# A change to a kernel

A Trainium2 kernel in raw Bass. Each change is traced through the code before it is run; then its result is given, and at the end why.

## The inputs

From the reference program:

~~~python
D_MODEL = 1024
BATCH = 1
SEQ = 512
DEPTH = 1
D_MIX = D_MODEL
ATT_HEADS = 8
ATT_KV_HEADS = 2
ATT_HEAD_DIM = 64
WINDOW = 128
ATT_BLOCK = 128
GLA_HEADS = 4
GLA_DK = 64
GLA_DV = 128
GLA_GATE_RANK = 16
GLA_TAU = 16.0
GLA_CHUNK = 64
PEER_HEADS = 8
PEER_QDIM = 256
N_KEYS = 128
N_EXPERTS = N_KEYS * N_KEYS
PEER_TOPK = 16
PEER_BLOCK = 128
NORM_EPS = 1e-6
ATT_Q_W = ATT_HEADS * ATT_HEAD_DIM
ATT_KV_W = ATT_KV_HEADS * ATT_HEAD_DIM
GLA_QK_W = GLA_HEADS * GLA_DK
GLA_V_W = GLA_HEADS * GLA_DV
IN_SIZES = (ATT_Q_W, ATT_KV_W, ATT_KV_W, GLA_QK_W, GLA_QK_W, GLA_V_W, GLA_V_W, GLA_GATE_RANK)
IN_WIDTH = sum(IN_SIZES)
CHUNK = 64
Q_BLOCK = 128
EPS = 1e-6
D_FF = 2816
N_MOD = 9
MLA_HEADS = 8
MLA_Q_RANK = 768
MLA_KV_RANK = 256
MLA_NOPE = 128
MLA_ROPE = 64
MLA_V = 128
ROPE_THETA = 10000.0
GDN_HEADS = 8
GDN_DK = 128
GDN_DV = 128
CONV_W = 4
N_BRANCH = 2
D_IN = sum(IN_SPLITS)
_drawn_inputs = setup_inputs
def setup_inputs(seed=0):
    out = dict(first_inputs(seed))
    for name, value in second_inputs(seed + 1).items():
        if name != "x":
            out[name + "_2"] = value
    return out
def setup_inputs(seed=0):
    import zlib
    import numpy as np
    out = dict(_drawn_inputs(seed))
    spreads = {}
    factors = {'b_ada': 3.802,
     'norm1_w': 8.0,
     'attn_sinks': 64.0,
     'gla_gate_bias': 8.0,
     'gla_norm_w': 8.0,
     'norm2_w': 8.0,
     'peer_wq': 3.906,
     'peer_subkeys': 3.896,
     'peer_u': 4.333,
     'peer_v': 3.869,
     'final_norm_w': 2.813,
     'b_ada_2': 7.28,
     'g_ffn1_2': 7.25,
     'g_mix_2': 6.02,
     'g_q_lat_2': 8.0,
     'w_uq_2': 3.418,
     'g_kv_lat_2': 8.0,
     'g_gdn_out_2': 8.0,
     'g_ffn2_2': 7.564}
    for name, (base, spread) in spreads.items():
        noise = np.random.default_rng([zlib.crc32(name.encode()), seed]).standard_normal(out[name].shape)
        drawn = base * np.exp(spread * noise) if base else spread * noise
        out[name] = __import__('jax').numpy.asarray(drawn.astype(out[name].dtype))
    for name, factor in factors.items():
        out[name] = (out[name] * factor).astype(out[name].dtype)
    return out
~~~

## The kernel

This version passes the check below. Parts that the changes do not touch are left out, as marked.

~~~python
import numpy as np
import concourse.bass as bass
from concourse import mybir
from contextlib import ExitStack
from itertools import chain
F32 = mybir.dt.float32
F32R = mybir.dt.float32r
U32 = mybir.dt.uint32
ALU = mybir.AluOpType
ACT = mybir.ActivationFunctionType
AX = mybir.AxisListType
MUL, ADD, SUB, MAX, MIN, EQ = ALU.mult, ALU.add, ALU.subtract, ALU.max, ALU.min, ALU.is_equal
# ... lines 13 to 24 left out
def columns(spec):
    at, out = 0, {}
# ... lines 27 to 32 left out
class Marks:
    def __init__(self, sem, step=1):
        self.sem, self.step, self.n, self.at, self.past, self.counting = sem, step, 0, {}, {}, True
    def begin(self, counting):
        self.n, self.past, self.counting = 0, {}, counting
    def then_inc(self, ins, *keys):
        ins.then_inc(self.sem, self.step)
        self.n += self.step
        for k in keys:
            self.at[k] = self.n
        return self.n
    def mark(self, key):
        self.at[key] = self.n
    def wait_ge(self, e, key):
        if isinstance(key, int):
            v = key
        else:
            v = self.at.get(key, 0) if self.counting else self.at[key]
        if v > self.past.get(id(e), 0):
            e.wait_ge(self.sem, v)
            self.past[id(e)] = v
# ... lines 54 to 69 left out
def build(nc, a, out, upto="end"):
# ... lines 71 to 74 left out
    PE, V, A, G = Marks(sem("pe_done")), Marks(sem("dve_done")), Marks(sem("act_done")), Marks(sem("pool_done"))
    engines = (PE, V, A, G)
    dmas = []
    def slot(name):
        m = Marks(sem(name), 16)
        dmas.append(m)
        return m
    class Phase:
        def __init__(self, tag):
            self.tag, self.stack = tag, ExitStack()
        def t(self, name, n, dt=F32, k=None):
            ap = self.stack.enter_context(nc.sbuf_tensor(f"{self.tag}_{name}", [128, n], dt))[:, :]
            return ap if k is None else ap.rearrange("p (k t) -> p k t", k=k)
        def parts(self, name, k=8):
            return self.t(name + "h", k * 512, F32R, k=k), self.t(name + "l", k * 512, F32R, k=k)
        def end(self):
            self.stack.close()
# ... lines 92 to 94 left out
    def behind(e, tag):
        for m in engines:
            m.wait_ge(e, ("end", tag))
# ... lines 98 to 101 left out
    ps_t = nc.alloc_psum_tensor("ps", [128, 8, 512], F32)
# ... lines 103 to 111 left out
    def vec(name):
        o, n = VCOL[name]
        return vec_t[:, o:o + n]
    def ps(b, k=1):
        return ps_t[:, b, :] if k == 1 else ps_t[:, b:b + k, :].rearrange("p b t -> p (b t)")
# ... lines 117 to 120 left out
    ident, ones, iota, reset = con("ident"), con("ones"), con("iota"), con("reset")
# ... lines 122 to 126 left out
    W_raw = sb("W", NR * 1024)
# ... lines 128 to 130 left out
    def weight(name, blk, n, kind):
        i = len(tiles)
        tiles.append((name, blk, n, kind))
        if kind == "split" and i not in own:
            split_of[i] = len(split_of)
        return i
    def w_raw(i):
        return W_raw[:, (i % NR) * 1024:(i % NR) * 1024 + tiles[i][2]]
# ... lines 139 to 141 left out
            if tiles[i - NR][3] == "plain":
# ... lines 143 to 148 left out
    def w_landed(e, i):
        w_slot[i % NR].wait_ge(e, ("w", i))
    def w_parts(i):
        if i in own:
            return own[i]
        s = split_of[i] % NS
        return W_h[:, s * 1024:s * 1024 + tiles[i][2]], W_l[:, s * 1024:s * 1024 + tiles[i][2]]
    tile_of = {}
    def w_hi(e, i):
        w_landed(e, i)
        if i not in own:
            s = split_of[i]
            tile_of[s] = i
            if s >= NS:
                PE.wait_ge(e, ("w", tile_of[s - NS]))
        A.then_inc(e.activation(w_parts(i)[0], w_raw(i), ACT.Copy), ("w_hi", i))
    lo_on_pool = set()
    def w_split(e, i):
        (G if i in lo_on_pool else V).wait_ge(e, ("w", i))
    def w_lo(e, i):
        hi, lo = w_parts(i)
        A.wait_ge(e, ("w_hi", i))
        (G if i in lo_on_pool else V).then_inc(e.tensor_tensor(lo, w_raw(i), hi.bitcast(F32), SUB), ("w", i))
    def pe_three(e, o, i, n, m, rhs, k0, nk, *keys):
        w_split(e, i)
        hi, lo = (w.rearrange("p (k m) -> p k m", k=n) for w in w_parts(i))
        for j in range(n):
            k = k0 + j
            e.matmul(o[0:m, :], hi[:, j, :], rhs[0][:, k, :], start=k == 0, stop=False)
            e.matmul(o[0:m, :], hi[:, j, :], rhs[1][:, k, :], start=False, stop=False)
            ins = e.matmul(o[0:m, :], lo[:, j, :], rhs[0][:, k, :], start=False, stop=k == nk - 1)
        PE.then_inc(ins, ("w", i), *keys)
    def pe_plain(e, o, i, n, m, rhs, *keys):
        w_landed(e, i)
        w = w_raw(i).rearrange("p (k m) -> p k m", k=n)
        for k in range(n):
            ins = e.matmul(o[0:m, :], w[:, k, :], rhs[:, k, :], start=k == 0, stop=k == n - 1)
        PE.then_inc(ins, ("w", i), *keys)
    R16 = tiny(16)
    R4 = R16[:, 0:12]
    mod1, mod2 = tiny(48), tiny(72)
    cs1, cs2 = tiny(8), tiny(8)
    eps1, eps2 = tiny(1), tiny(1)
    def mac(e, acc, w, cs, k):
        if k == 0:
# ... lines 194 to 209 stand in the diff
                s = n % self.nw
                if n >= self.nw:
# ... lines 212 to 222 stand in the diff
                cs = cs1 if self.groups[i][0] == 1 else cs2
                V.then_inc(mac(e, self.acc[:, i % self.na, :], self.W[:, s, :], cs, n % 8), (self.tag, "mac", n))
        def pe(self, e, i):
# ... lines 226 to 236 stand in the diff
            self.adds = [k for k in range(1, 8) if k not in order]
        def square(self, k):
            at = 512 * (k % 2 + 1) if k else 0
            return DG_t[:, at:at + 512]
# ... lines 241 to 252 left out
                V.then_inc(e.tensor_tensor(self.square(0), self.square(0), self.square(k), ADD), (self.tag, "add", k),
                           (self.tag, "add"))
# ... lines 255 to 263 left out
        def root_act(self, e):
            V.wait_ge(e, "eps")
            PE.wait_ge(e, (self.tag, "sq", self.order[-1]))
            A.then_inc(e.activation(self.s, self.bank[:, 0:4], ACT.Sqrt, bias=eps1, scale=1.0 / D), (self.tag, "root"))
# ... lines 268 to 286 left out
    class Modulated:
        def __init__(self, norm, parts, ph, wcols, shift, before, room=0):
            self.norm, self.tag, self.hi, self.lo, self.w, self.shift = norm, norm.tag, *parts, wcols, shift
            if room:
                ph.t("room", room)
            self.before, self.xr, self.rows = before, ph.t("XR", 1536, k=3), None
        def act(self, e, beside=None):
            self.norm.root_act(e)
            behind(e, self.before)
            for k in range(8):
# ... lines 297 to 299 left out
                A.then_inc(e.activation(self.hi[:, k, :], self.xr[:, k % 3, :], ACT.Identity,
                                        bias=self.shift[:, k:k + 1]), (self.tag, "hi", k))
        def dve(self, e, late, beside=None):
            self.norm.root_dve(e)
            if late is not None:
                w_lo(e, late)
            behind(e, self.before)
            for k in range(9):
                if k < 8:
                    if beside:
                        beside(e, k)
                    if k >= 3:
                        V.wait_ge(e, (self.tag, "lo", k - 3))
                    self.norm.scale_dve(e, k, self.xr[:, k % 3, :], self.w, (self.tag, "xr", k), rows=self.rows)
                if k:
                    A.wait_ge(e, (self.tag, "hi", k - 1))
                    V.then_inc(e.scalar_tensor_tensor(
                        out=self.lo[:, k - 1, :], in0=self.xr[:, (k - 1) % 3, :], scalar=self.shift[:, k - 1:k],
                        in1=self.hi[:, k - 1, :].bitcast(F32), op0=ADD, op1=SUB), (self.tag, "lo", k - 1))
# ... lines 319 to 332 left out
    class TwoNorms(Norm):
        def __init__(self, tag, bank, ready, w):
            Norm.__init__(self, tag, bank, ready, range(8))
            self.w, self.first = w, tiny(4)
            self.cols = tiny(16).rearrange("p (k s) -> p k s", s=2)
# ... lines 338 to 379 left out
    class Early:
        def __init__(self, tag, ts, gains, shift, xs, rows):
            self.tag, self.ts, self.gains, self.shift, self.xs = tag, ts, gains, shift, xs
            self.bias, (self.rb, self.tmp) = tiny(len(ts)), rows
            for j, i in enumerate(ts):
                bias_key[i] = (tag, "bias", j)
        def bias_pe(self, e, j, o):
# ... lines 387 to 390 left out
            PE.then_inc(ins, (self.tag, "bias", j))
        def bias_dve(self, e, j0, j1, o):
            PE.wait_ge(e, (self.tag, "bias", j1 - 1))
            V.then_inc(e.tensor_copy(self.bias[:, j0:j1], o[:, j0:j1]), *((self.tag, "bias", j) for j in range(j0, j1)))
        def row_act(self, e, k):
            A.then_inc(e.activation(self.xs[0][:, k, :], X[:, k, :], ACT.Copy, scale=self.gains[:, k:k + 1]),
# ... lines 397 to 402 left out
        def step_pe(self, e, j, k, o, *keys):
            hi, lo = (w.rearrange("p (k m) -> p k m", k=8) for w in w_parts(self.ts[j]))
# ... lines 405 to 411 left out
        def rows_act(self, e, norm):
            PE.wait_ge(e, (norm.tag, "rstd"))
            A.then_inc(e.activation(self.rb, norm.bank, ACT.Copy), (norm.tag, "rows"))
        def out_dve(self, e, o, to, *keys):
            V.then_inc(e.tensor_tensor(to, o, self.rb, MUL), *keys)
    def split_act(e, tag, parts, src, n=8):
        for k in range(n):
            A.then_inc(e.activation(parts[0][:, k, :], src[:, k, :], ACT.Copy), (tag, "hi", k))
    def split_dve(e, tag, parts, src, n=8):
        for k in range(n):
            A.wait_ge(e, (tag, "hi", k))
            V.then_inc(e.tensor_tensor(parts[1][:, k, :], src[:, k, :], parts[0][:, k, :].bitcast(F32), SUB),
                       (tag, "lo", k))
# ... lines 425 to 431 stand in the diff
    aq, ak = P.t("aq", 2048, k=4), P.t("ak", 512)
    gq, gk, gg = P.t("gq", 1024, k=2), P.t("gk", 1024, k=2), P.t("gg", 2048, k=4)
# ... lines 434 to 436 left out
    MX = P.t("MX", 4096, k=8)
    w1 = tiny(8)
    n1 = Norm("n1", 0, lambda e, k: x_in.wait_ge(e, "x"), range(8))
    n2n = Norm("n2", 0, lambda e, k: V.wait_ge(e, ("x1", k)), ("S", 7))
# ... lines 441 to 449 left out
    PW = Phase("swa")
    AW1 = PW.t("AW", 3072, k=3)
    QK = [[PW.t(f"{n}{i}", 1024, k=2) for n in ("Q", "K")] for i in range(2)]
    AT = PW.t("AT", 2048, k=4)
    S_all, cd = PW.t("S", 2048), PW.t("cd", 16)
# ... lines 455 to 463 stand in the diff
    m_swa, m_gla = con("m_swa"), con("m_gla").bitcast(U32)
    ADA = [(g, k) for g in (1, 0) for k in range(8)]
    AW0 = [x[:, 1024 * i:1024 * i + 1024] for x, n in ((flat(aq), 2), (flat(gg), 2), (flat(vt), 2), (flat(la), 1),
                                                       (flat(lt_), 1), (flat(B), 1), (flat(gq), 1), (flat(gk), 1),
                                                       (AWL, 1), (flat(MX), 4)) for i in range(n)]
    ada_w = {x: AW0[i] for i, x in enumerate(ADA)}
    ada_in = {x: slot(f"ada_in{i}") for i, x in enumerate(ADA)}
    GLA_IN, SWA_IN = [("p", nb) for nb in (7, 8, 5, 6)], [("p", nb) for nb in (4, 0, 1, 2, 3)] + [("t", 0)]
    LAST_IN = [("t", c) for c in range(1, 5)] + [("p", nb) for nb in range(9, 13)]
    IN_TILES = GLA_IN + SWA_IN + LAST_IN
    MIX_ORDER = ["lr", GLA_IN[0], ("g", 0), ("g", 1)] + IN_TILES[1:]
    own[len(tiles)] = LRW
    t_lr = weight("w_in_lr", 0, 128, "split")
    t_in = {}
    for key in IN_TILES:
# ... lines 479 to 485 stand in the diff
        con_in.then_inc(e.dma_start(con1[:, 0:256], a["consts"][:, 0:256]), "con")
# ... lines 487 to 489 left out
    def ada1_pool(e):
        PE.wait_ge(e, ("across", 1))
        cont_in.then_inc(e.dma_start(con1[:, 256:2048], a["consts"][:, 256:2048]), "con")
    def ada1_act(e):
        con_in.wait_ge(e, "con")
        A.then_inc(e.activation(cs1, vec("c"), ACT.Silu), "cs1")
        A.then_inc(e.activation(cs2, vec("c_2"), ACT.Silu), "cs2")
# ... lines 497 to 500 left out
        for key in IN_TILES[0:2]:
            w_hi(e, t_in[key])
        V.wait_ge(e, ("mod1", 0))
        for k in range(8):
            V.wait_ge(e, ("n1", "xr", k))
            A.then_inc(e.activation(H[0][:, k, :], XR[:, k, :], ACT.Identity, bias=mod1[:, k:k + 1]), ("H", k))
    def ada1_pe(e):
# ... lines 508 to 522 left out
        PE.then_inc(ins, ("across", 0))
# ... lines 524 to 531 left out
    def ada1_dve(e):
# ... lines 533 to 545 left out
        V.then_inc(e.scalar_tensor_tensor(out=w1, in0=mod1[:, 8:16], scalar=1.0, in1=vec("norm1_w"), op0=ADD, op1=MUL),
                   "w1")
# ... lines 548 to 554 left out
        for k in range(8):
            if k + 3 < 8:
                n1.scale_dve(e, k + 3, XR[:, k + 3, :], w1, ("n1", "xr", k + 3))
            A.wait_ge(e, ("H", k))
            V.then_inc(e.scalar_tensor_tensor(out=H[1][:, k, :], in0=XR[:, k, :], scalar=mod1[:, k:k + 1],
# ... lines 560 to 562 left out
    def proj_act(e, nb):
        PE.wait_ge(e, ("proj", nb))
# ... lines 565 to 571 left out
        A.then_inc(ins, ("proj", nb))
    def tokens_act(e, c):
# ... lines 574 to 576 left out
        A.then_inc(e.activation(TT, in_bank[("t", c)], ACT.Copy), ("tok", c))
# ... lines 578 to 582 left out
    def tokens_back(e, c):
        PE.wait_ge(e, ("turned", c))
        A.then_inc(e.activation(dst_tok[c], v4(in_bank[("t", c)]), ACT.Copy), ("vt", c))
# ... lines 586 to 593 stand in the diff
        if i >= 2:
            last = MIX_ORDER[i - 2]
            if last == "lr":
                A.wait_ge(e, "lr")
            elif last[0] == "p":
                A.wait_ge(e, ("proj", last[1]))
# ... lines 600 to 603 left out
    def in_pe(e):
        turn = None
        for key in IN_TILES[1:]:
# ... lines 607 to 609 left out
            hi, lo = (w.rearrange("p (k m) -> p k m", k=8) for w in w_parts(i))
            for q in range(4):
# ... lines 612 to 615 left out
                if q == 3:
                    PE.then_inc(ins, ("w", i), ("proj" if key[0] == "p" else "tok", key[1]))
# ... lines 618 to 621 left out
    def first_pe(e):
        pair = ((t_lr, 16, "lr"), (t_in[IN_TILES[0]], 128, ("proj", IN_TILES[0][1])))
        outs = in_bank["lr"], in_bank[IN_TILES[0]]
        for i, m, key in pair:
            w_split(e, i)
        steps = [(t, k) for k in range(6) for t in (0, 1)] + [(t, k) for t in (0, 1) for k in (6, 7)]
        for t, k in steps:
            i, m, key = pair[t]
            hi, lo = (w.rearrange("p (k m) -> p k m", k=8) for w in w_parts(i))
            o = outs[t][0:m, :]
            A.wait_ge(e, ("H", k))
# ... lines 633 to 681 left out
        A.then_inc(e.activation(E, E, ACT.Exp, scale=-1.0 / 16.0), ("E2", lv))
# ... lines 683 to 703 left out
    def link_pe(e, key):
# ... lines 705 to 710 left out
        elif kind == "kh":
            V.wait_ge(e, "kx")
            for tb in (2 * n, 2 * n + 1):
                for c in range(2):
                    at = (tb % 2) * 256 + c * 128
                    ins = tr(e, o[:, at:at + 128], KX[:, c, sl4[tb]])
            PE.then_inc(ins, key)
        elif kind == "st":
            V.wait_ge(e, ("kh", n))
            A.wait_ge(e, ("vt", 4))
            for m in range(2 * n, min(2 * n + 2, 7)):
                tb, p0, at = m // 2, 64 * (m % 2), 256 * (m % 2)
# ... lines 723 to 758 left out
    def link_dve(e, key):
# ... lines 760 to 766 left out
        elif kind == "st":
            PE.wait_ge(e, key)
            A.wait_ge(e, "cd")
            for m in range(2 * n, min(2 * n + 2, 7)):
                for c in range(2):
                    at = 256 * (m % 2) + c * 128
# ... lines 773 to 796 left out
            V.then_inc(e.tensor_tensor(GO[:, n, :], GO[:, n, :], gg[:, n, :], MUL), ("mx", n))
# ... lines 798 to 810 left out
        g, nb = SWA[i]
        w_ = 256 if nb else 128
        S, PT, st = SWS[i % 2]
# ... lines 814 to 817 left out
        g, nb, w_, k0, nk, S, PT, st = swa_view(i)
# ... lines 819 to 830 left out
        g, nb, w_, k0, nk, S, PT, st = swa_view(i)
# ... lines 832 to 839 left out
        g, nb, w_, k0, nk, S, PT, st = swa_view(i)
# ... lines 841 to 850 left out
        g, nb, w_, k0, nk, S, PT, (m4, s4, e4, n4) = swa_view(i)
# ... lines 852 to 860 left out
        V.then_inc(e.scalar_tensor_tensor(out=S, in0=sp[:, :, 0:w_], scalar=0.125, in1=mask, op0=MUL, op1=ADD),
                   ("swa", 1, i))
        V.wait_ge(e, ("swa", 1, i))
        V.then_inc(e.tensor_reduce(m4, S, AX.X, MAX), ("swa", 2, i))
        V.wait_ge(e, ("swa", 2, i))
        V.then_inc(e.tensor_tensor(m4, m4, sk, MAX), ("swa", 3, i))
        V.wait_ge(e, ("swa", 3, i))
        V.then_inc(e.tensor_scalar(n4, m4, -1.0, None, MUL), ("swa", "n", i))
        V.wait_ge(e, ("swa", "n", i))
        V.then_inc(e.tensor_tensor(e4, n4, sk, ADD), ("swa", 4, i))
    def weights_act(e, i):
        g, nb, w_, k0, nk, S, PT, (m4, s4, e4, n4) = swa_view(i)
# ... lines 873 to 877 left out
        g, nb, w_, k0, nk, S, PT, (m4, s4, e4, n4) = swa_view(i)
        A.wait_ge(e, ("swa_e", i))
        V.then_inc(e.tensor_tensor(s4, s4, e4, ADD), ("swa", 7, i))
# ... lines 881 to 883 left out
        V.then_inc(e.tensor_tensor(S, S, s4.unsqueeze(2).broadcast_to([128, 4, w_]), MUL), ("swa", 9, i))
    def turned_act(e, i):
        g, nb, w_, k0, nk, S, PT, st = swa_view(i)
# ... lines 887 to 890 left out
            A.then_inc(e.activation(PT[:, kb, :], ps(2 + kb), ACT.Copy), ("pt", i, kb))
# ... lines 892 to 896 left out
                                ps(4)[r0:r0 + 64, :].rearrange("p (j q) -> p j q", j=4), ACT.Copy), ("swa_o", i))
# ... lines 898 to 903 left out
    STEP_TILES, done = [], 0
# ... lines 905 to 961 left out
        A.then_inc(e.activation(lt_, lt_, ACT.Exp, scale=-1.0), "lt2")
        evict_act(e, 1)
        A.wait_ge(e, "lt2")
        A.then_inc(e.activation(lt_, lt_, ACT.Ln, bias=1.0), "lt3")
# ... lines 966 to 998 left out
    def mix1_dve(e):
# ... lines 1000 to 1006 left out
        V.then_inc(e.scalar_tensor_tensor(out=la, in0=la, scalar=0.0, in1=lt_, op0=MIN, op1=SUB), "la2")
# ... lines 1008 to 1035 left out
        for i in range(10):
# ... lines 1037 to 1040 left out
            if i == 0:
                w_lo(e, t_in[IN_TILES[13]])
            if STEP_LINKS[i][0]:
                link_dve(e, STEP_LINKS[i][0])
# ... lines 1045 to 1052 stand in the diff
        PE.wait_ge(e, ("across", 0))
        for n in range(24):
            if n >= 3:
                V.wait_ge(e, ("mac1", 2 + (n - 3) // 8, (n - 3) % 8))
# ... lines 1057 to 1110 stand in the diff
    Y, GS, EX, IR = PP.t("Y", 1024), PP.t("GS", 128), PP.t("EX", 128, U32), PP.t("IR", 128, F32R)
    J, TD = 4, 384
    HTh, HTl = PP.t("HTh", 2 * TD, F32R, k=2), PP.t("HTl", 2 * TD, F32R, k=2)
    TG, HK = PP.t("TG", 2 * TD, k=2), PP.t("HK", 1024)
    P0 = Phase("peert")
# ... lines 1116 to 1118 left out
    P1 = Phase("peerq")
# ... lines 1120 to 1139 left out
    P3 = Phase("peerv")
    HD, HA, HG = (P3.t(n, 128) for n in ("HD", "HA", "HG"))
    HI = P3.t("HI", 2 * TD, k=2)
    GR = [P3.t("GR0", J * TD)]
    P3.t("EA", 896)
# ... lines 1145 to 1159 stand in the diff
    PRE = [2 + p * 126 // NPRE for p in range(NPRE)]
    REST = [j for j in range(128) if j not in PRE]
    pre_of, rest_of = ({j: n for n, j in enumerate(x)} for x in (PRE, REST))
    t_pre, t_rest = ([weight("peer_u", j, 1024, "split") for j in x] for x in (PRE, REST))
    t_u = t_pre + t_rest
    NPOOL = 12
    lo_on_pool.update(t_q[2:] + t_u[0:NPOOL])
# ... lines 1167 to 1199 left out
        for nb in range(1, 17):
# ... lines 1201 to 1214 left out
        for nb in range(16):
# ... lines 1216 to 1224 left out
        for nb in range(17):
# ... lines 1226 to 1257 left out
        V.then_inc(e.scalar_tensor_tensor(out=IJ[0], in0=PAB[0], scalar=9.0, in1=PAB[1], op0=EQ, op1=MUL))
# ... lines 1259 to 1330 left out
    def hidden_pe(e, o, i, *keys):
        w_split(e, i)
        hi, lo = (w.rearrange("p (k m) -> p k m", k=8) for w in w_parts(i))
# ... lines 1334 to 1352 left out
    def query_pool(e):
# ... lines 1354 to 1486 left out
    def v_hi(e, j):
# ... lines 1488 to 1490 left out
        A.then_inc(e.activation(VH[:, j % 2, :], VR[:, j % 3, :], ACT.Copy), ("vh", j))
    def v_lo(e, j):
        A.wait_ge(e, ("vh", j))
        V.then_inc(e.tensor_tensor(VL[:, j % 2, :], VR[:, j % 3, :], VH[:, j % 2, :].bitcast(F32), SUB), ("vl", j))
# ... lines 1495 to 1505 left out
    def dense_sp(e):
        gates_written(e)
        gr_load(e, 0)
        gr_load(e, 1)
# ... lines 1510 to 1515 stand in the diff
            v_load(e, j + 3)
            if j + 2 in pre_of:
# ... lines 1518 to 1523 stand in the diff
                V.wait_ge(e, ("y", k - NUV))
            uv_in[k % NUV].then_inc(e.indirect_dma_start(
                UV[:, k % NUV, :], None, a["peer_uv"], bass.IndirectOffsetOnAxis(ap=EX[:, k:k + 1], axis=0)), ("uv", k))
# ... lines 1527 to 1533 left out
    def dense_pe(e):
        A.wait_ge(e, ("gb", NQ - 1))
        for j in range(129):
            if j in rest_of:
                n = rest_of[j]
# ... lines 1539 to 1544 stand in the diff
                V.wait_ge(e, ("vl", n))
                V.wait_ge(e, ("htl", n))
                if n == 0:
                    A.wait_ge(e, ("pg", NPRE - 1))
                    V.wait_ge(e, ("chosen", 2))
                for blk in range(3):
                    for half in range(2):
# ... lines 1552 to 1561 left out
    def dense_act(e):
        V.wait_ge(e, "EX")
        for j in range(129):
# ... lines 1565 to 1568 left out
            if j:
# ... lines 1570 to 1573 left out
                A.then_inc(e.activation(HG[:, k:k + 1], HA[:, k:k + 1], ACT.Copy, scale=GS[:, k:k + 1]), ("hg", k))
            if j in rest_of:
                n = rest_of[j]
                PE.wait_ge(e, ("a", j))
                if n >= 2:
                    V.wait_ge(e, ("htl", REST[n - 2]))
                A.then_inc(e.activation(TG[:, n % 2, :], ps(n % 2)[:, 0:TD], ACT.Gelu), ("gelu", j))
            if j < 128:
# ... lines 1582 to 1584 left out
                A.then_inc(e.activation(HTh[:, j % 2, :], rows_of(j), ACT.Copy), ("hth", j))
        for i in ff1.all[0:2]:
            w_hi(e, i)
    def dense_dve(e):
        def y_add(k):
            A.wait_ge(e, ("hg", k))
# ... lines 1591 to 1597 stand in the diff
            g = j // J
            if j + 1 in rest_of:
                w_lo(e, t_rest[rest_of[j + 1]])
# ... lines 1601 to 1603 left out
            uv_in[j % NUV].wait_ge(e, ("uv", j))
            u = UV[:, j % NUV, 0:1024]
# ... lines 1606 to 1609 left out
            else:
                A.wait_ge(e, ("gelu", j))
            gr_in[g % 2].wait_ge(e, ("gr", g))
            x = rows_of(j)
            xb = x.rearrange("p (b t) -> p b t", b=12)
            V.then_inc(e.tensor_tensor(
# ... lines 1616 to 1621 stand in the diff
    def sums(blk):
        return Y if blk == 3 else YB[:, blk, :]
    FIN_BANK = [2, 3, 4, 5, 6, 2, 3, 4]
    f1n = TwoNorms("f1", 0, lambda e, k: V.wait_ge(e, ("x2", k)), vec("final_norm_w"))
    def fin_act(e):
        V.wait_ge(e, ("vl", 127))
        for blk in range(3):
            PE.wait_ge(e, ("peer sum", blk))
            A.then_inc(e.activation(YB[:, blk, 0:512], ps(2 + 2 * blk), ACT.Copy), ("yb", blk))
        behind(e, "dense")
# ... lines 1632 to 1637 left out
    def fin_dve(e):
# ... lines 1639 to 1646 left out
        for k in range(9):
# ... lines 1648 to 1652 left out
            if k:
                ff1.early.row_dve(e, k - 1)
        w_lo(e, ff1.all[2])
        f1n.mean_dve(e)
    def turn_back_pe(e, k, blks):
# ... lines 1658 to 1660 left out
            ins = tr(e, ps(FIN_BANK[k])[:, sl4[blk]], sums(blk)[:, k * 128:k * 128 + 128])
        if blks[-1] == 3:
# ... lines 1663 to 1668 stand in the diff
        for k in range(2):
            turn_back_pe(e, k, (0,))
# ... lines 1671 to 1683 left out
        V.wait_ge(e, (ff1.early.tag, "bias", 0))
# ... lines 1685 to 1691 left out
    class FeedForward:
        def __init__(self, norm, n, g, m0, before, ada=None, early=0):
            self.tag = tag = norm.tag
            self.g, self.m0, self.before = g, m0, before
            P = Phase(tag)
            self.H = P.parts("H")
            self.wc, self.hg = tiny(8), tiny(8)
            M = Phase(tag + "m")
            self.norm = Modulated(norm, self.H, M, self.wc, mod2[:, m0:m0 + 8], before, 1536 if early else 0)
            rows = (M.t("RB", 512), M.t("TP", 512)) if early else (None, None)
            self.norm.rows = rows[0]
            M.end()
            self.HF = P.parts("HF", FF)
            self.TM = P.t("TM", 1024, k=2)
            self.ada = Ada2(tag + "a", ada, P, 0, 2, 2) if ada else None
            P.end()
            self.tiles = [weight(f"{n}_{w}_2", nb, 1024, "split") for nb in range(FF) for w in ("gate", "up")]
            self.down = [[(weight(f"{n}_down_2", (nb, c), 128 * k, "split"), 8 * c, k)
                          for c, k in enumerate((8, 8, 6))] for nb in range(8)]
            self.all = self.tiles + [i for row in self.down for i, _, _ in row]
            self.ne = early
            if early:
                xs = self.HF[1].rearrange("p k t -> p (k t)")[:, 3072:11264]
                self.early = Early(tag + "e", self.all[0:early], self.wc, mod2[:, m0:m0 + 8],
                                   [x.rearrange("p (k t) -> p k t", k=8) for x in (xs[:, 0:4096], xs[:, 4096:8192])],
                                   rows)
# ... lines 1718 to 1720 left out
        def scales(self, e):
            V.then_inc(e.scalar_tensor_tensor(out=self.wc, in0=mod2[:, self.m0 + 8:self.m0 + 16], scalar=1.0,
                                              in1=vec(self.g), op0=ADD, op1=MUL), (self.tag, "wc"))
            if self.ne:
                V.wait_ge(e, (self.tag, "wc"))
                V.then_inc(e.tensor_tensor(self.wc, self.wc, self.norm.norm.w, MUL), (self.tag, "wc"))
            if not self.ada:
                self.half_gate(e)
        def half_gate(self, e):
            V.then_inc(e.tensor_scalar(self.hg, mod2[:, self.m0 + 16:self.m0 + 24], 0.5, None, MUL), (self.tag, "hg"))
        def pe(self, e, then):
            tag = self.tag
            if self.ne:
                for k in range(8):
                    if k == 4:
                        self.norm.norm.root_pe(e)
                    self.early.step_pe(e, 1, k, ps(2), (tag, "t", 1))
                V.wait_ge(e, (self.early.tag, "bias", 2))
                for k in range(8):
                    self.early.step_pe(e, 2, k, ps(3), (tag, "t", 2))
                behind(e, self.before)
                self.rows_pe(e, 3)
                self.norm.norm.first_pe(e, ps(7))
            else:
                self.norm.norm.root_pe(e)
                behind(e, self.before)
                self.norm.pe_two(e, [ps(1), ps(2)], self.tiles[0:2], (128, 128), [(tag, "t", 0), (tag, "t", 1)])
            for t, i in enumerate(self.tiles):
                if t >= (4 if self.ne else 2):
                    if t >= 4:
                        (V if t % 2 else A).wait_ge(e, (tag, "out", t - 4))
                    pe_three(e, ps(1 + t % 4), i, 8, 128, self.H, 0, 8, (tag, "t", t))
                if self.ada and t % 8 == 0 and t:
                    self.ada.pe(e, t // 8 - 1)
            for nb in range(8):
                if nb >= 3:
                    V.wait_ge(e, (tag, "x", nb - 3))
                for i, k0, n in self.down[nb]:
                    V.wait_ge(e, (tag, "hf", k0 + n - 1))
                    pe_three(e, ps(5 + nb % 3), i, n, 128, self.HF, k0, FF, (tag, "d", nb))
                if self.ada and nb in (1, 4):
                    self.ada.pe(e, 5 if nb == 1 else 6)
            for k in then.order:
                then.sq_pe(e, k)
        def rows_pe(self, e, t):
            i, o = self.tiles[t], ps(1 + t % 4)
            w_split(e, i)
            hi, lo = (w.rearrange("p (k m) -> p k m", k=8) for w in w_parts(i))
# ... lines 1769 to 1879 left out
    ff1 = FeedForward(f1n, "w1", "g_ffn1_2", 0, "fin", [(2, g) for g in range(2, 9)], 3)
# ... lines 1881 to 2061 left out
        V.then_inc(e.scalar_tensor_tensor(out=wc4, in0=mod2[:, 32:40], scalar=1.0, in1=vec("g_mix_2"), op0=ADD, op1=MUL),
                   "wc4")
# ... lines 2064 to 2074 left out
        V.then_inc(e.scalar_tensor_tensor(out=ab[0:8, :], in0=ab[0:8, :], scalar=0.0, in1=R[0:8, :], op0=MAX, op1=ADD))
# ... lines 2076 to 2225 left out
        for s, key in enumerate(spill):
# ... lines 2227 to 2320 left out
        A.then_inc(e.activation(inner(h), inner(h), ACT.Exp, scale=-1.0), ("ean", h))
# ... lines 2322 to 2686 left out
    class Branch:
        def __init__(self, tag, ts, ahead, g0, parts, GATE, sums, banks):
            self.ahead, self.banks = ts + ahead, banks
            self.tag, self.ts, self.g0, self.parts, self.GATE, self.sums = tag, ts, g0, parts, GATE, sums
# ... lines 2691 to 2698 left out
        def bank(self, nb):
# ... lines 2700 to 2705 left out
        def pieces_pe(self, e, nb):
# ... lines 2707 to 2710 left out
            hi, lo = (w.rearrange("p (k m) -> p k m", k=8) for w in w_parts(self.ts[nb]))
# ... lines 2712 to 2800 left out
    def attend_dve(e, h):
        P_, PTm, st_ = MC[h % 2]
        b = 3 * (h % 2)
        for q in range(4):
# ... lines 2805 to 2818 left out
            P = P_[:, q % 2, 0:w_]
# ... lines 2820 to 2832 left out
        for nb in range(8):
# ... lines 2834 to 2865 left out
        for nb in range(8):
# ... lines 2867 to 2869 left out
        for nb in range(8):
# ... lines 2871 to 2874 left out
        for nb in range(8):
# ... lines 2876 to 2890 left out
        for nb in range(2, 8):
# ... lines 2892 to 2924 left out
        for tag, stage in (("ada1", ada1_pe), ("swa", mix1_pe), ("wout1", wout1_pe),
                           ("query", query_pe), ("gates", gates_pe), ("dense", dense_pe), ("fin", fin_pe),                            ("ffn1", lambda e: ff1.pe(e, m2n)), ("mix2", mix2_pe), ("delta", delta_pe), ("state", state_pe),
                           ("heads", heads_pe), ("b2", b2_pe),
                           ("wout2", wout2_pe), ("ffn2", lambda e: ff2.pe(e, ne)), ("end", end_pe)):
# ... lines 2929 to 2931 left out
    def vector(e):
        for tag, stage in (("ada1", ada1_dve), ("swa", mix1_dve), ("wout1", wout1_dve),
# ... lines 2934 to 2936 left out
            if tag in on:
                stage(e)
            V.mark(("end", tag))
    def scalar(e):
        for tag, stage in (("ada1", ada1_act), ("swa", mix1_act), ("wout1", wout1_act),
                           ("query", query_act), ("gates", gates_act), ("dense", dense_act), ("fin", fin_act),                            ("ffn1", lambda e: ff1.act(e, m2n, [t_ab, t_row[0]])), ("mix2", mix2_act), ("delta", delta_act), ("state", state_act),
                           ("heads", heads_act),
                           ("b2", b2_act), ("wout2", wout2_act), ("ffn2", lambda e: ff2.act(e, ne, [])), ("end", end_act)):
            if tag in on and stage:
# ... lines 2946 to 2952 stand in the diff
            if tag in on and stage:
                stage(e)
            G.mark(("end", tag))
    def sync(e):
        ada1_sp(e)
        for i in range(t_wout[0]):
            w_load(e, i)
        for i in t_wout:
# ... lines 2961 to 3047 left out
def lay_out(x):
# ... lines 3049 to 3093 left out
    at = 0
# ... lines 3095 to 3138 left out
~~~

## The check

Each version is built for the chip and then run in the instruction-level simulator with its race detector on. The run must end, and the outputs must be finite and agree with the reference within bounds. A version can fail by a data race, a semaphore race, a deadlock, NaN or inf, wrong values, a read of memory that it has not written, or a refusal by the build. The simulator fills memory that was never written with NaN and refuses most reads of bytes that still belong to an earlier tile.

## Change 1, to the kernel above

~~~diff
--- before.py
+++ after.py
@@ -194,16 +194,18 @@
             return e.tensor_scalar(acc, w, cs[:, 0:1], None, MUL)
         V.wait_ge(e, V.n)
         return e.scalar_tensor_tensor(out=acc, in0=w, scalar=cs[:, k:k + 1], in1=acc, op0=MUL, op1=ADD)
-    def across_pe(e, b, acc, key):
-        for n in range(8):
-            ins = e.matmul(ps(b)[:, n:n + 1], acc[:, n * 128:n * 128 + 128], ones[:, 0:1], start=True, stop=True)
+    def across_pe(e, b, acc, key, at=0):
+        for n in range(at, at + 8):
+            ins = e.matmul(ps(b)[:, n:n + 1], acc[:, (n - at) * 128:(n - at) * 128 + 128], ones[:, 0:1], start=True,
+                           stop=True)
         PE.then_inc(ins, key)
-    def across_dve(e, b, bname, g, mod, key, done):
+    def across_dve(e, b, bname, g, mod, key, done, at=0):
         PE.wait_ge(e, key)
-        V.then_inc(e.tensor_tensor(mod[:, g * 8:g * 8 + 8], ps(b)[:, 0:8], vec(bname)[:, g * 8:g * 8 + 8], ADD), done)
+        V.then_inc(e.tensor_tensor(mod[:, g * 8:g * 8 + 8], ps(b)[:, at:at + 8], vec(bname)[:, g * 8:g * 8 + 8], ADD), done)
     class Ada2:
-        def __init__(self, tag, groups, ph, bank, nw, na):
+        def __init__(self, tag, groups, ph, bank, nw, na, at=0, slots=None):
             self.tag, self.groups, self.n, self.bank, self.nw, self.na = tag, groups, len(groups), bank, nw, na
+            self.at, self.slots = at, slots or aw_slot
             self.W, self.acc = ph.t("AW", 1024 * nw, k=nw), ph.t("AA", 1024 * na, k=na)
         def load(self, e, n):
             if n < 8 * self.n:
@@ -212,11 +214,11 @@
                     V.wait_ge(e, (self.tag, "mac", n - self.nw))
                 branch, g = self.groups[n // 8]
                 w = a["w_ada" if branch == 1 else "w_ada_2"]
-                aw_slot[s].then_inc(e.dma_start(self.W[:, s, :], w[8 * g + n % 8]), (self.tag, n))
+                self.slots[s].then_inc(e.dma_start(self.W[:, s, :], w[8 * g + n % 8]), (self.tag, n))
         def mac(self, e, n):
             if n < 8 * self.n:
                 s = n % self.nw
-                aw_slot[s].wait_ge(e, (self.tag, n))
+                self.slots[s].wait_ge(e, (self.tag, n))
                 i = n // 8
                 if n % 8 == 0 and i >= self.na:
                     PE.wait_ge(e, (self.tag, "across", i - self.na))
@@ -226,11 +228,12 @@
             V.wait_ge(e, (self.tag, "mac", 8 * i + 7))
             if i:
                 V.wait_ge(e, (self.tag, "mod", i - 1))
-            across_pe(e, self.bank, self.acc[:, i % self.na, :], (self.tag, "across", i))
+            across_pe(e, self.bank, self.acc[:, i % self.na, :], (self.tag, "across", i), self.at)
         def dve(self, e, i):
             branch, g = self.groups[i]
             bias, mod = ("b_ada", mod1) if branch == 1 else ("b_ada_2", mod2)
-            across_dve(e, self.bank, bias, g, mod, (self.tag, "across", i), (self.tag, "mod", i))
+            across_dve(e, self.bank, bias, g, mod, (self.tag, "across", i), (self.tag, "mod", i),
+                       self.at)
     class Norm:
         def __init__(self, tag, bank, ready, order):
             self.tag, self.bank, self.ready, self.s, self.order = tag, ps(bank), ready, tiny(4), order
@@ -425,7 +428,7 @@
     def residual(e, nb, gate, o, *keys):
         V.then_inc(e.scalar_tensor_tensor(out=X[:, nb, :], in0=o, scalar=gate[:, nb:nb + 1], in1=X[:, nb, :],
                                           op0=MUL, op1=ADD), *keys)
-    aw_slot = [slot(f"aw_in{i}") for i in range(3)]
+    aw_slot, ad_slot = [slot(f"aw_in{i}") for i in range(3)], [slot("ad_in")]
     con_in, cont_in, x_in, out_done = slot("con_in"), slot("cont_in"), slot("x_in"), slot("out_done")
     P = Phase("mix1")
     H = P.parts("H")
@@ -455,9 +458,6 @@
     SWS = [(flat(gq), flat(gk), PW.t("st0", 16)), (flat(B), flat(QK[1][0]), PW.t("st1", 16))]
     PW.end()
     AA1 = DG_t[:, 0:1024]
-    PG = Phase("adaw")
-    ada2a = Ada2("ada2a", [(1, 5), (2, 0), (2, 1)], PG, 1, 3, 2)
-    PG.end()
     P.end()
     dst = [aq[:, i, :] for i in range(4)] + [ak] + [gq[:, i, :] for i in range(2)] + [gk[:, i, :] for i in range(2)] \
         + [gg[:, i, :] for i in range(4)]
@@ -479,7 +479,9 @@
         t_in[key] = weight("w_in" if key[0] == "p" else "w_in_v", key[1], 1024, "split")
         if key == GLA_IN[0]:
             t_gate = weight("gate_up", 0, 256, "plain")
-    t_wout = [weight("w_out", nb, 1024, "plain") for nb in range(8)]
+    t_wout = [weight("w_out", nb, 1024, "split") for nb in range(8)]
+    SPLITS = [t_in[key] for key in IN_TILES] + t_wout
+    OUT_ROWS, OUT_BANK = [4, 5, 6, 7, 0, 1, 2, 3], [1, 2, 3, 4, 5, 6, 7, 1]
     SWA = [(i % 2, i // 2) for i in range(8)]
     def ada1_sp(e):
         con_in.then_inc(e.dma_start(vec_t, a["vecs"]), "vec")
@@ -586,8 +588,7 @@
     def evict_act(e, j):
         kind, n = IN_TILES[j]
         (proj_act if kind == "p" else tokens_act)(e, n)
-        if j + 2 < len(IN_TILES):
-            w_hi(e, t_in[IN_TILES[j + 2]])
+        w_hi(e, SPLITS[j + 2])
     in_bank = {key: ps(5 + i % 2) for i, key in enumerate(MIX_ORDER)}
     def in_bank_free(e, key):
         i = MIX_ORDER.index(key)
@@ -1045,8 +1046,7 @@
             x = macs1_dve(e, x, STEP_MACS[i])
             for key in STEP_TILES[i]:
                 j = IN_TILES.index(key)
-                if j + 2 < len(IN_TILES):
-                    w_lo(e, t_in[IN_TILES[j + 2]])
+                w_lo(e, SPLITS[j + 2])
             if STEP_LINKS[i][1]:
                 link_dve(e, STEP_LINKS[i][1])
     def mix1_pool(e):
@@ -1057,54 +1057,55 @@
             aw_slot[n % 3].then_inc(e.dma_start(AW1[:, n % 3, :], a["w_ada"][16 + n]), ("a1", n))
             if n == 2:
                 G.then_inc(e.memset(AT, 0.0), "AT")
+    def mixed_act(e, ks):
+        PE.wait_ge(e, ("proj", 12))
+        for k in ks:
+            if k >= 4:
+                V.wait_ge(e, ("mx", k - 4))
+            else:
+                A.wait_ge(e, ("swa_o", 7))
+            A.then_inc(e.activation(H[0][:, k, :], MX[:, k, :], ACT.Copy), ("mx hi", k))
+    def mixed_dve(e, ks):
+        for k in ks:
+            A.wait_ge(e, ("mx hi", k))
+            V.then_inc(e.tensor_tensor(H[1][:, k, :], MX[:, k, :], H[0][:, k, :].bitcast(F32), SUB), ("mx lo", k))
     def wout1_pe(e):
-        for nb in range(8):
-            if nb >= 4:
-                V.wait_ge(e, ("x1", nb - 4))
-            if nb == 4:
-                ada2a.pe(e, 0)
+        for nb in range(2):
+            w_split(e, t_wout[nb])
+        V.wait_ge(e, ("swa", 1, 7))
+        A.wait_ge(e, ("pt", 7, 1))
+        for i, k in enumerate(OUT_ROWS):
+            for nb in range(2):
+                o = ps(OUT_BANK[nb])
+                hi, lo = (w.rearrange("p (k m) -> p k m", k=8) for w in w_parts(t_wout[nb]))
+                A.wait_ge(e, ("mx hi", k))
+                e.matmul(o, hi[:, k, :], H[0][:, k, :], start=i == 0, stop=False)
+                e.matmul(o, lo[:, k, :], H[0][:, k, :], start=False, stop=False)
+                V.wait_ge(e, ("mx lo", k))
+                ins = e.matmul(o, hi[:, k, :], H[1][:, k, :], start=False, stop=i == 7)
+                if i == 7:
+                    PE.then_inc(ins, ("w", t_wout[nb]), ("wout1", nb))
+        for nb in range(2, 8):
             if nb == 7:
-                ada2a.pe(e, 1)
-            if nb:
-                pe_plain(e, ps(4 + nb % 4), t_wout[nb], 8, 128, MX, ("wout1", nb))
-            else:
-                w_landed(e, t_wout[0])
-                w = w_raw(t_wout[0]).rearrange("p (k m) -> p k m", k=8)
-                A.wait_ge(e, ("swa_o", 7))
-                for k in range(8):
-                    if k >= 4:
-                        V.wait_ge(e, ("mx", k - 4))
-                    ins = e.matmul(ps(4), w[:, k, :], MX[:, k, :], start=k == 0, stop=k == 7)
-                PE.then_inc(ins, ("w", t_wout[0]), ("wout1", 0))
-        ada2a.pe(e, 2)
+                V.wait_ge(e, ("x1", 0))
+            pe_three(e, ps(OUT_BANK[nb]), t_wout[nb], 8, 128, H, 0, 8, ("wout1", nb))
         for k in n2n.order:
             n2n.sq_pe(e, k)
     def wout1_dve(e):
-        behind(e, "swa")
+        mixed_dve(e, OUT_ROWS)
         for nb in range(8):
-            if nb == 7:
-                w_lo(e, t_q[0])
-            if nb == 5:
-                ada2a.dve(e, 0)
-            for n in range(3 * nb, 3 * nb + 3):
-                ada2a.mac(e, n)
             n2n.add_dve(e, nb - 1)
             PE.wait_ge(e, ("wout1", nb))
-            residual(e, nb, mod1[:, 16:24], ps(4 + nb % 4), ("x1", nb))
-            if nb == 6:
-                ada2a.dve(e, 1)
-        ada2a.dve(e, 2)
+            residual(e, nb, mod1[:, 16:24], ps(OUT_BANK[nb]), ("x1", nb))
+            if nb < 7:
+                w_lo(e, (t_wout + t_q)[nb + 2])
         V.then_inc(e.scalar_tensor_tensor(out=w2, in0=mod1[:, 32:40], scalar=1.0, in1=vec("norm2_w"), op0=ADD, op1=MUL),
                    "w2")
     def wout1_act(e):
+        mixed_act(e, OUT_ROWS)
         for k in range(8):
+            w_hi(e, (t_wout + t_q)[k + 2])
             n2n.sq_act(e, k)
-            if k in (5, 6):
-                w_hi(e, t_q[k - 5])
-    def wout1_pool(e):
-        behind(e, "swa")
-        for n in range(24):
-            ada2a.load(e, n)
     PP = Phase("peer")
     H2 = PP.parts("H")
     w2 = tiny(8)
@@ -1145,15 +1146,16 @@
     VR = P3.t("VR", 3072, k=3)
     GR.append(P3.t("GR1", J * TD))
     VH, VL = P3.t("VH", 2048, F32R, k=2), P3.t("VL", 2048, F32R, k=2)
-    NUV = 5
+    NUV = 4
     UV = P3.t("UV", NUV * 2048, k=NUV)
+    ada2a = Ada2("ada2a", [(1, 5), (2, 0), (2, 1)], P3, 0, 1, 1, 504, ad_slot)
     P3.end()
     YB = VR
     PP.end()
     sk_in = slot("sk_in")
     gd_out, gr_in = [slot(f"gd_out{i}") for i in range(2)], [slot(f"gr_in{i}") for i in range(2)]
     v_in = [slot(f"v_in{i}") for i in range(3)]
-    uv_in = [slot(f"uv_in{i}") for i in range(5)]
+    uv_in = [slot(f"uv_in{i}") for i in range(4)]
     hs_out, hi_in = [slot(f"hs_out{i}") for i in range(NHS)], [slot(f"hi_in{i}") for i in range(2)]
     t_q = [weight("peer_wq", nb, 1024, "split") for nb in range(16)]
     NPRE = 54
@@ -1510,6 +1512,8 @@
         hidden_written(e)
         n = 3
         for j in range(128):
+            if j + 2 in MAC_AT:
+                ada2a.load(e, MAC_AT[j + 2])
             if j in rest_of and n < len(t_rest):
                 w_load(e, t_rest[n])
                 n += 1
@@ -1518,6 +1522,8 @@
                 hi_load(e, pre_of[j + 2])
             if j % J == J - 1:
                 gr_load(e, j // J + 2)
+    MAC_AT = {4 + 5 * n: n for n in range(24)}
+    ACROSS_AT = {MAC_J + 2: (n - 7) // 8 for MAC_J, n in MAC_AT.items() if n % 8 == 7}
     def uv_load(e, k):
         if k < 128:
             if k >= NUV:
@@ -1539,6 +1545,8 @@
                 if n >= 2:
                     A.wait_ge(e, ("gelu", REST[n - 2]))
                 hidden_pe(e, ps(n % 2)[:, 0:TD], t_rest[n], ("a", j))
+            if j in ACROSS_AT:
+                ada2a.pe(e, ACROSS_AT[j])
             if j:
                 n = j - 1
                 s = n % 2
@@ -1591,7 +1599,6 @@
             V.wait_ge(e, ("y", k - 1))
             V.then_inc(e.scalar_tensor_tensor(out=Y, in0=UV[:, k % NUV, 1024:2048], scalar=HG[:, k:k + 1], in1=Y,
                                               op0=MUL, op1=ADD), ("y", k))
-        ff1.scales(e)
         A.wait_ge(e, "hk")
         V.then_inc(e.memset(Y, 0.0), ("y", -1))
         for j in range(128):
@@ -1616,6 +1623,13 @@
                 xb, xb, GR[g % 2].rearrange("p (b j t) -> p b j t", b=12, j=J)[:, :, j % J, :], MUL), ("tg", j))
             A.wait_ge(e, ("hth", j))
             V.then_inc(e.tensor_tensor(HTl[:, j % 2, :], x, HTh[:, j % 2, :].bitcast(F32), SUB), ("htl", j))
+            if j in MAC_AT:
+                ada2a.mac(e, MAC_AT[j])
+            if j in ACROSS_AT:
+                ada2a.dve(e, ACROSS_AT[j])
+            if j == 123:
+                V.wait_ge(e, ("ada2a", "mod", 2))
+                ff1.scales(e)
         y_add(127)
         for i in ff1.all[0:2]:
             w_lo(e, i)
@@ -1663,6 +1677,7 @@
             PE.then_inc(ins, ("yt", k))
     def fin_pe(e):
         A.wait_ge(e, ("gelu", REST[-1]))
+        V.wait_ge(e, ("ada2a", "mod", 1))
         ff1.early.bias_pe(e, 0, ps(1))
         A.wait_ge(e, ("yb", 0))
         V.wait_ge(e, ("yb", 0))
@@ -2946,7 +2961,7 @@
                 stage(e)
             A.mark(("end", tag))
     def gpsimd(e):
-        for tag, stage in (("ada1", ada1_pool), ("swa", mix1_pool), ("wout1", wout1_pool), ("query", query_pool),
+        for tag, stage in (("ada1", ada1_pool), ("swa", mix1_pool), ("wout1", None), ("query", query_pool),
                            ("gates", gates_pool), ("dense", dense_pool), ("fin", None), ("ffn1", ff1.pool), ("mix2", None),
                            ("delta", rows_pool), ("state", state_pool), ("heads", br1.pool),
                            ("b2", b2_pool), ("wout2", None), ("ffn2", None)):
~~~

### Trace

1. The diff, hunk by hunk.
   - `across_pe`, `across_dve` and `Ada2` gain a column offset `at` and their own DMA slots.
   - `ad_slot` is added (one semaphore) and `uv_in` goes from 5 to 4.
   - Phase `adaw` is dropped. `ada2a` moves into P3 with bank 0, nw=1, na=1, at=504.
   - `t_wout` becomes "split". `SPLITS`, `OUT_ROWS` and `OUT_BANK` are new, and `evict_act` and `mix1_dve` index `SPLITS`.
   - `mixed_act` and `mixed_dve` split MX into H. `wout1_*` is rewritten over banks 1 to 7, and `wout1_pool` is removed.
   - In the dense stage SP loads, DVE macs and PE across matmuls follow `MAC_AT` and `ACROSS_AT`. `ff1.scales` moves to j == 123.
   - `fin_pe` gains a wait on mod 1.

2. P3 space. UV drops from 10240 to 8192 words. AW and AA add 1024 each. The growth is zero. Semaphores: one added, one removed.

3. Does `SPLITS[j + 2]` run off the end? IN_TILES holds 4+6+8 = 18 keys and `t_wout` 8, so j = 17 gives index 19, `t_wout[1]`. `wout1_pe` starts with `t_wout[0]` and `[1]`, and `wout1_act` converts indices 2 to 9 while DVE's `w_lo` covers 2 to 8. That ends at `t_q[0]` low and `t_q[1]` high, as the removed lines did. PE at nb needs low nb, issued after x1 of nb−2, so no cycle appears.

4. Does writing H disturb the projections? `mixed_act` has `PE.wait_ge(e, ("proj", 12))`, and ("p", 12) is the last key of LAST_IN, so every reader of H is finished. MX rows 4 to 7 wait on `("mx", k - 4)` and rows 0 to 3 on `("swa_o", 7)`. PE waits "mx hi" and "mx lo" per row on the first two blocks, and later blocks come after them in order. Bank 1 is used again at nb=7, after `("x1", 0)`.

5. Does `ada2a` stall with one slot? Load n is issued at SP j = 2+5n and waits for mac n−1, at DVE j = 5n−1. Load 0 is at j=2 for mac at 4; load 7 at j=37 waits for the mac at j=34; load 23 at j=117 waits for j=114. The DVE needs for those trips (`v_load(j + 3)`, weights three ahead, `hi_load` two ahead) are issued at earlier SP trips. Mac 8 at j=44 waits across 0, issued by PE at j=41. No cycle.

6. Data of `mod`: groups are (1,5), (2,0), (2,1), finished at DVE j = 41, 81, 121. `ff1.scales` at 123 waits mod 2 and reads mod2 columns 8 to 16, group (2,1). `bias_pe` needs group (2,0), covered by the added wait on mod 1. The old memory of AW and AA under earlier phases depends on left-out lines (`gates_written`, `hidden_written`), so nothing is concluded there.

7. Bank 0 in the dense stage. `hidden_pe(e, ps(n % 2)[:, 0:TD], ...)` uses columns 0 to 383 of banks 0 and 1; across uses columns 504 to 511 of bank 0. The bytes are disjoint, and PE issues each group whole, so the `start=True` of the across matmuls clears bits of no open group. The question is engines meeting in one bank: the Trainium skill's PSUM page says any two engines on one bank and quadrant collide even at disjoint columns, and that a guard should go by bank.

8. Positions. PRE is 2 + p*126//54 = 2 + floor(7p/3), the residues 2, 4, 6 mod 7. Trips 41, 81 and 121 are all in PRE.
   - Trip 41: PRE entries up to 40 number 17, so REST 40 has n=23 (bank 1), 38 has n=22 (bank 0) and 42 has n=24 (bank 0).
   - Trip 81: 35 PRE entries up to 82, so 80 has n=46 (bank 0), 82 has n=47, 84 has n=48.
   - Trip 121: 51 entries up to 120, so 119 has n=68 (bank 0), 120 has n=69, 122 has n=70 (bank 0).

9. Is the across write ordered after the Gelu read of bank 0?
   - At 41 PE waits mac 7, issued by DVE at j=39. DVE passed `A.wait_ge(e, ("gelu", 38))` at j=38, so this one is closed.
   - At 121 the mac at j=119 follows the wait for gelu 119; closed.
   - At 81 the mac 15 sits in DVE j=79, while bank 0 was written by hidden 80 and is read by gelu 80. PE at trip 80 then waits only vl 79 and htl 79, both before gelu 80. Nothing orders gelu 80, ACT reading ps(0), before the across matmuls of PE trip 81. The pair is unordered, though about 18 matmuls lie between.

10. Is the DVE read of ps(0)[:, 504:512] ordered before the next PE write to bank 0? At trip 41 `ada2a.dve` is the last piece of DVE iteration 41. PE trip 42 issues hidden n=24 into bank 0. Its printed waits are gelu REST[22] = 38 and `w_split` on `t_rest[24]`. That low half is written by `w_lo(e, t_rest[rest_of[j + 1]])` near the head of DVE iteration 41, before the read. Between them, the rest of PE trip 41 waits vl 40 and htl 40, older still. So the hidden matmuls of trip 42 may run while DVE reads the same bank.

11. How close in time? After htl 40, PE has the 18 or so sum matmuls of n=40, about 4 µs at 512 columns. DVE iteration 41 has `w_lo`, `v_lo`, the UV product and y_add at 1024 fp32 elements each, then two operations of 384, some 5 to 6 µs, and then the read. Hidden 42 streams matmuls into bank 0 for several microseconds. The two overlap readily. The middle lines of `hidden_pe` are left out, but its call passes no key that names the across read. Trip 122 (n=70, bank 0) repeats the pattern with the read of trip 121. Trip 84 does not: its `w_lo` stands in DVE iteration 83, after the read of 81.

12. Weighing. The splits, indices and loads close. The first unguarded pair met is PE's hidden 42 against DVE's across read in bank 0, followed by gelu 80 against the across write. Values in the bytes themselves stay correct, so the expected form is a PSUM bank conflict. The remaining doubt is whether the detector flags accesses at disjoint columns. The forecast is a data race.

Verdict before the run: it fails with a data race (chance of passing: 30 in 100).

### Result

The version failed with a data race.

~~~text
PsumBankConflict: PSUM bank conflict (core 0): DVE READ(ps) and the earlier PE WRITE(ps) both use PSUM bank 0, partitions 0-31, and nothing orders them: the earlier instruction is PE instruction #4579 and engine DVE is only synchronized with PE instructions through #4537.
Prior Instruction I-6565 :  PE Matmult out=[dt.float32@ps_set:[[4096, 128], [1, 384]]] in=[dt.float32r@peer_Hh_set+3584:[[4096, 128], [1, 384]], dt.float32r@Wl_set+896:[[2048, 128], [1, 128]]] start_tensor_calc=False stop_tensor_calc=True tile_size=(128, 128) tile_position=(0, 0)  update:S[pe_done]++1
Current Instruction I-19903 : DVE TensorTensor wait:S[pe_done]>=384 out=[dt.float32@small_set+56:[[320, 128], [1, 8]]] in=[dt.float32@ps_set+504:[[4096, 128], [1, 8]], dt.float32@vecs_sb_set+48:[[310, 128], [1, 8]]] op=AluOpType.add  update:S[dve_done]++1
~~~

## Trying a fix

Step 10 found it: PE I-6565, #4579, is a hidden matmul into `ps_set` columns 0-383; DVE I-19903 reads `ps_set+504`, synchronized through #4537. A repair can order the read before `w_lo`, which that hidden block already awaits. Step 9's `gelu` 80 pair needs a PE wait.

~~~diff
--- before.py
+++ after.py
@@ -1547,4 +1547,5 @@
                 hidden_pe(e, ps(n % 2)[:, 0:TD], t_rest[n], ("a", j))
             if j in ACROSS_AT:
+                A.wait_ge(e, ("gelu", j - 1))
                 ada2a.pe(e, ACROSS_AT[j])
             if j:
@@ -1604,4 +1605,6 @@
         for j in range(128):
             g = j // J
+            if j in ACROSS_AT:
+                ada2a.dve(e, ACROSS_AT[j])
             if j + 1 in rest_of:
                 w_lo(e, t_rest[rest_of[j + 1]])
@@ -1626,6 +1629,4 @@
             if j in MAC_AT:
                 ada2a.mac(e, MAC_AT[j])
-            if j in ACROSS_AT:
-                ada2a.dve(e, ACROSS_AT[j])
             if j == 123:
                 V.wait_ge(e, ("ada2a", "mod", 2))
~~~

At 41 and 121 the next `w_lo` follows the read, so `w_split` holds the next hidden block back; at 81 the later `w_lo` does. Trips 40, 80 and 120 are in REST, so each awaited `gelu` exists. DVE now waits for the across matmuls at the iteration head, and these need only DVE work from earlier iterations, so a cycle is unlikely. Faults in later stages could still be hidden behind this one. Chance of passing: 80 in 100.

The patched version passed the check.

The run confirms that the repaired program passes; it was not run on a chip. It cures the DVE read pair that the message named. The `gelu` 80 wait closes a pair that no message showed, and no run tested it alone. At 41 and 121 the wait for `gelu` 40 and 120 is more order than needed, since those reads are in bank 1. Moving the read before `w_lo` is one repair, not the only one: a PE wait for the `mod` mark of that across sum before the next hidden block in bank 0 would order the pair too.

## Why change 1 failed

The rule is from the Trainium skill's PSUM page: two engines are kept apart by bank and quadrant, not by address. Before the change, across used bank 1 during `wout1`, whose printed products used banks 4 to 7, so it shared no bank with them. By the page, a chip is harmed where the accesses overlap in time: error 1004, and mostly wrong data in a colliding read.

The trace in hindsight. Steps 8 and 10 decided it.

Step 12's "Values in the bytes themselves stay correct" does not hold on a chip for the values that DVE reads: the PSUM page says that colliding readers mostly get wrong data, even at disjoint columns. The result settles that step's doubt: disjoint columns are flagged.

The repeat at trip 122 is closed by the same move of the DVE read.

Step 6 left the reuse of AW and AA memory open on left-out lines; the passing run reports no fault there.

To carry over. When a small result is put in spare columns of a PSUM bank that another pipeline is using, check by bank and quadrant that any two accesses there by different engines, reads included, are ordered by a wait, whichever columns they use. List the bank index for the trips around it.
